# A change to a kernel

A Trainium2 kernel in raw Bass. Each change is traced through the code before it is run; then its result is given, and at the end why.

## The inputs

From the reference program:

~~~python
D_MODEL = 1024
BATCH = 1
SEQ = 256
DEPTH = 1
CTX_LEN = 256
GRID_W = 64
MIX_W = D_MODEL
F_W = MIX_W // 2
F_GROUPS = 4
F_GROUP_W = F_W // F_GROUPS
DN_W = MIX_W - F_W
DN_HEADS = 4
DK = DN_W // DN_HEADS
DV = DN_W // DN_HEADS
QK_W = DN_HEADS * DK
V_W = DN_HEADS * DV
CONV_CH = 2 * QK_W + V_W
W_IN = F_W + CONV_CH + V_W + 4 * DN_HEADS
CONV_K = 3
CHUNK = 64
N_GROUPS = 4
EXPERTS_PER_GROUP = 8
N_EXPERTS = N_GROUPS * EXPERTS_PER_GROUP
TOP_K = 2
D_EXPERT = D_MODEL // 2
MOE_BLOCK = 128
EPS = 1e-6
DEPTH_2 = 2
N_MEM = 256
ROPE_THETA = 500000.0
Q_BLOCK = 128
MLA_HEADS = 8
MLA_NOPE = 64
MLA_ROPE = 32
MLA_V = 64
MLA_Q_LORA = 384
MLA_KV_LORA = 256
SGU_GROUPS = 4
SGU_GROUP_DIM = 64
SGU_WIDTH = SGU_GROUPS * SGU_GROUP_DIM
SGU_CHUNK = 128
DIFF_HEADS = 4
DIFF_QK_DIM = 32
DIFF_V_DIM = 2 * DIFF_QK_DIM
DIFF_ROT = (2 * DIFF_QK_DIM) // 4 // 2
MIX_WIDTH = MLA_HEADS * MLA_V + SGU_WIDTH + DIFF_HEADS * DIFF_V_DIM
P_CQ = MLA_Q_LORA
P_CKV = MLA_KV_LORA
P_KR = MLA_ROPE
def setup_inputs(seed=0):
    out = dict(first_inputs(seed))
    for name, value in second_inputs(seed + 1).items():
        if name != "x":
            out[name + "_2"] = value
    return out
def setup_inputs(seed=0):
    import zlib
    import numpy as np
    out = dict(_drawn_inputs(seed))
    spreads = {}
    factors = {'c_ctx': 3.241,
     'b_mod': 3.002,
     'norm1_g': 4.751,
     'onorm_g': 5.153,
     'norm2_g': 4.104,
     'b_group': 34.559,
     'b_router': 6.402,
     'mla_cq_g_2': 8.0,
     'mla_ckv_g_2': 4.325,
     'diff_lam_k1_2': 3.22,
     'diff_lam_k2_2': 3.563,
     'ffn_conv_b_2': 5.746,
     'sgu_norm_g_2': 3.955,
     'sgu_b_s_2': 4.087,
     'diff_sub_g_2': 3.681}
    for name, (base, spread) in spreads.items():
        noise = np.random.default_rng([zlib.crc32(name.encode()), seed]).standard_normal(out[name].shape)
        drawn = base * np.exp(spread * noise) if base else spread * noise
        out[name] = jnp.asarray(drawn.astype(out[name].dtype))
    for name, factor in factors.items():
        out[name] = (out[name] * factor).astype(out[name].dtype)
    return out
~~~

## The kernel

This version passes the check below. Parts that the changes do not touch are left out, as marked.

~~~python
from contextlib import ExitStack
import concourse.bass as bass
from concourse import mybir
F32 = mybir.dt.float32
I32 = mybir.dt.int32
ALU = mybir.AluOpType
ACT = mybir.ActivationFunctionType
AX = mybir.AxisListType
P = 128
D = 1024
T = 256
TT = T // P
KC = D // P
# ... lines 14 to 19 left out
SLOT = 2048
SLOTS = 12
# ... lines 22 to 27 left out
LAYERS = 2
SLOTN = 64
PAIRS = NEXP // 2
# ... lines 31 to 38 stand in the diff
S_EXP = 6
PAIRED = [k for k in range(2, 1 + 6 * LAYERS) if k % 2 == 0 or k < 6 * LAYERS - 2]
C_FIRST = 2 * P + 16 + N_FREQ
S_PRE = S_MOD_A + S_IN + S_MOD_B + S_OUT
BASE = 4
# ... lines 44 to 48 left out
    at, out = 0, {}
# ... lines 50 to 63 left out
def constants():
    import numpy as np
    c = np.zeros((P, N_CST), np.float32)
    def put(name, a):
        o, n = CST[name]
        c[:, o:o + n] = np.asarray(a, np.float64).reshape(P, n)
# ... lines 70 to 84 left out
    put("invf", np.tile(np.concatenate([f1, f2]), (P, 1)))
    put("first4", np.tile(np.arange(4, 0, -1), (P, 1)))
    put("first8", np.tile(np.arange(8, 0, -1), (P, 1)))
    put("iota", np.tile(np.arange(SLOTN), (P, 1)))
    return c, np.ascontiguousarray(dft, np.float32)
def trunk_kernel(nc, stream, par_d, row_d, cst_d, dft_d, xc_d, mem_d, pos_d, sguw_d, out_d):
    ctx = ExitStack()
    with ctx:
        def sb(name, shape, dt=F32):
            return ctx.enter_context(nc.sbuf_tensor(name, shape, dt))
        def sem(name):
            return ctx.enter_context(nc.semaphore(name))
        ring = sb("ring", [P, SLOTS, SLOT])
        cst = sb("cst", [P, N_CST])
        par = sb("par", [P, N_PAR])
        row = sb("row", [P, N_ROW])
        xT = sb("xT", [P, KC, T])
        small = sb("small", [P, 1600])
# ... lines 103 to 108 stand in the diff
            for d in dims:
                n *= d
            v = t[:, at:at + n]
            if len(dims) == 2:
                v = v.rearrange("p (a b) -> p a b", a=dims[0])
            elif len(dims) == 3:
                v = v.rearrange("p (a b c) -> p a b c", a=dims[0], b=dims[1])
            return v
# ... lines 117 to 135 left out
        def bank(b, *dims):
            n = 1
            for d in dims:
                n *= d
            k = -(-n // 512)
            v = ps[:, b:b + k, :].rearrange("p a b -> p (a b)")[:, 0:n]
            if len(dims) == 2:
                v = v.rearrange("p (a b) -> p a b", a=dims[0])
            elif len(dims) == 3:
                v = v.rearrange("p (a b c) -> p a b c", a=dims[0], b=dims[1])
            return v
        def over(a, shape, axis=1):
            return a.unsqueeze(axis).to_broadcast(shape)
# ... lines 149 to 166 left out
        cvec, rst = S(36), S(TT)
# ... lines 168 to 174 left out
        r1v = S(7, TT)
# ... lines 176 to 182 left out
        def A(at, *dims):
            return view(arena, at, *dims)
# ... lines 185 to 234 left out
        sq = A(2048, KC, T)
# ... lines 236 to 267 left out
        memn, km = [view(ring[:, (BASE + LATE + n) % SLOTS, :], 0, KC, T) for n in range(2)]
        vm = view(ring[:, (BASE + LATE + 2) % SLOTS, :], 0, TT, D)
# ... lines 270 to 288 stand in the diff
        proj_ps, proj_ev = sem("proj_ps"), sem("proj_ev")
        conv_ok, act_ok = sem("conv_ok"), sem("act_ok")
        l2_sq, l2_ps = sem("l2_sq"), sem("l2_ps")
        gate_v, gate_a, gate_ps = sem("gate_v"), sem("gate_a"), sem("gate_ps")
# ... lines 293 to 299 left out
        vt_ok, ks_ps, r_ok, t2_ps, v2_ok, vc_ok, st_ps, s_ok = [
            sem("ch_" + n) for n in ("vtok", "ks", "r", "t", "v2", "v", "st", "s")]
# ... lines 302 to 308 stand in the diff
        y_ps, ylow_ok, tr_ps, yhigh_ok = sem("y_ps"), sem("ylow_ok"), sem("tr_ps"), sem("yhigh_ok")
        hidT_ok, selT_ok = sem("hidT_ok"), sem("selT_ok")
        selw_ps = sem("selw_ps")
        rank_dn = sem("rank_dn")
        full2 = [sem(f"slot_full_late{i}") for i in range(LATE)]
        late_ps, late_ev, memN_ok = sem("late_ps"), sem("late_ev"), sem("memN_ok")
        shB_ok, sh_ps = [sem("shift_" + n) for n in ("in", "ps")]
        xq_ok, xs_ps, xr_ok, xc_ok, hc_ok = [sem("norm_" + n) for n in ("sq", "sum", "root", "x", "h")]
        y_sum, yg_ok = sem("proj_y"), sem("proj_yg")
        xp_ok = sem("norm_pairs")
        cq_ok, cs_ps, cv_ok, sm_ok = sem("cv_sq"), sem("cv_sum"), sem("cv_ok"), sem("small_root")
        free2 = sem("slots_free_late")
# ... lines 321 to 323 left out
        sc_ps, max_ok, exp_ok, p_ok, pt_ps, pt_ev, o2_ps, o2_ev = [
            sem("at_" + n) for n in ("sc", "max", "exp", "p", "pt", "ptev", "o", "oev")]
# ... lines 326 to 331 stand in the diff
            return 12 * l + (u if u < 4 else 4 + (u - 4) // 2 if u < 12 else u - 4)
        def blocks(v):
            v = v.rearrange("p (c h m) -> p h c m", c=KC, h=2)
            return v[:, 0, 0:4], v[:, 0, 4:8], v[:, 1, 0:4], v[:, 1, 4:8]
        def products(b):
            return bank(b, 8, P)
        hs2 = A(6656, 4, 4, P)
        wq = [A(10752, 4, 4, P), A(2048, 4, 4, P)]
        def sums_at(l, part, n):
            return W_SUMS * l + SUMS_AT[part] + n
        def joins_at(l, part, n):
            return W_JOINS * l + JOINS_AT[part] + n
        def y_at(l, part, n):
            return Y_SUMS * l + Y_AT[part] + n
        def win_slot(l):
            return out_slot(l, 0) - 9 - (KV_HEADS[l] + 4) // 2
        def out_slot(l, k):
            return up_slot(l, 0) - (14, 4)[k] - (2 if l + 1 < LAYERS else 0)
        def up_slot(l, i):
            n = KV_START // 2
            for k in range(l + 1):
# ... lines 353 to 359 stand in the diff
        def _(sp):
            sp.dma_start(par[:, 0:N_FIRST], par_d[:, 0:N_FIRST]).then_inc(ld_first, 16)
            sp.dma_start(cst[:, 0:C_FIRST], cst_d[:, 0:C_FIRST]).then_inc(ld_first, 16)
            for n in (0, 1, 2, 3, 4, S_MOD_A, 5, 6, 7):
                sp.dma_start(ring[:, n, :], stream[n]).then_inc(full[n], 16)
            sp.dma_start(cst[:, C_FIRST:], cst_d[:, C_FIRST:]).then_inc(ld_cst, 16)
            sp.dma_start(row[:, :], row_d).then_inc(ld_cst, 16)
            sp.dma_start(ring[:, S_MOD_A + 1, :], stream[S_MOD_A + 1]).then_inc(full[S_MOD_A + 1], 16)
            sp.dma_start(par[:, N_FIRST:], par_d[:, N_FIRST:]).then_inc(ld_par, 16)
            for n in range(S_MOD_A + 2, SLOTS):
                sp.dma_start(ring[:, n, :], stream[n]).then_inc(full[n], 16)
            for n in range(SLOTS, S_PRE):
                sp.wait_ge(free, pre_slot(n) + 1 if n < SLOTS + BASE else n - BASE + 1)
                sp.dma_start(ring[:, pre_slot(n), :], stream[n]).then_inc(full[pre_slot(n)], 16)
            def moe_slot(j):
                return ring[:, (BASE + j) % SLOTS, :]
            for j in range(SLOTS):
                if j < SLOTS - BASE:
                    sp.wait_ge(o_ps, 2)
                else:
                    sp.wait_ge(free, S_PRE - SLOTS + j + 1)
                sp.dma_start(moe_slot(j), stream[S_PRE + j]).then_inc(full[(BASE + j) % SLOTS], 16)
            with sp.Fori(1, PAIRS) as i:
                for j in range(SLOTS):
                    sp.wait_ge(free, i * SLOTS + (S_PRE + j + 1 - SLOTS))
                    sp.dma_start(moe_slot(j), stream[i * SLOTS + (S_PRE + j)]).then_inc(full[(BASE + j) % SLOTS], 16)
            sp.wait_ge(rounds_ok, 1)
            rounds = sp.value_load(rounds_i[0:1, 0:1], min_val=1, max_val=T // SLOTN)
            with sp.If(rounds > 1):
                with sp.Fori(1, rounds) as r:
                    with sp.Fori(0, PAIRS) as i:
                        for j in range(SLOTS):
                            sp.wait_ge(free, r * S_MOE + i * SLOTS + (S_PRE + j + 1 - SLOTS))
                            sp.dma_start(moe_slot(j), stream[i * SLOTS + (S_PRE + j)]).then_inc(full[(BASE + j) % SLOTS], 16)
# ... lines 394 to 396 left out
            for j in range(LATE):
                sp.wait_ge(free, rounds * S_MOE + (S_PRE + j + 1 - SLOTS))
                sp.dma_start(late_slot(j), stream[S_PRE + S_MOE + j]).then_inc(full2[j], 16)
            with sp.Fori(0, n2 // LATE - 1) as r:
                for j in range(LATE):
                    sp.wait_ge(free2, r * LATE + (j + 1))
# ... lines 403 to 419 left out
        def _(pool):
            nc.gpsimd.memset(arena[:, 6144:12960], 0.0).then_inc(zeroed, 1)
            def tt(out, a, b, op=ALU.mult):
                return nc.gpsimd.tensor_tensor(out, a, b, op)
            steps = [0]
            def link(ins):
                steps[0] += 1
                ins.then_inc(pl_step, 1)
                pool.wait_ge(pl_step, steps[0])
# ... lines 429 to 432 left out
            pool.wait_ge(free, SLOTS)
            nc.gpsimd.memset(bB, 0.0)
            nc.gpsimd.memset(bF, 0.0).then_inc(fill_ok, 1)
            for k in range(4):
                pool.wait_ge(exp_ok2, 9 + k)
                tt(gQ[:, k], gQ[:, k], over(C(f"cum{k % 2}"), full_h)).then_inc(gq_ok, 1)
# ... lines 439 to 451 left out
            for s in range(1, 4):
                v = bF[:, 8 * s + 4:8 * s + 8, :]
                tt(v, v, over(beta[:, 1, s ^ 1, :], full_h, 2)).then_inc(fsp_ok, 1)
# ... lines 455 to 463 left out
            def pair_sums(k):
                for c in (2, 4):
                    pool.wait_ge(xq_ok, 8 * k + c + 2)
                    i = tt(sq[:, 0:2, :], sq[:, 0:2, :], sq[:, c:c + 2, :], ALU.add)
# ... lines 468 to 474 stand in the diff
                    mem_gain(memn, 1)
# ... lines 476 to 483 left out
            def link(ins):
                reached(mark(ins))
            return link, mark, reached
        def new_signal(eng):
            counts = {}
            def signal(ins, s, wait=True):
                counts[s.name] = counts.get(s.name, 0) + 1
                ins.then_inc(s, 1)
                if wait:
                    eng.wait_ge(s, counts[s.name])
                return counts[s.name]
            return signal
        @block.tensor
        def _(pe):
# ... lines 498 to 501 left out
            def mm(out, lhsT, rhs, start=True, stop=True, inc=None, tr=False, skip=False):
                if tr:
                    i = nc.tensor.transpose(out, lhsT, rhs)
                else:
                    i = nc.tensor.matmul(out, lhsT, rhs, start=start, stop=stop, skip_group_check=skip)
                if inc is not None:
                    i.then_inc(inc, 1)
                elif pend[0]:
                    i.then_inc(free2 if late[0] else free, pend[0])
                    pend[0] = 0
                return i
            def arrive():
                n = pos[0]
                pos[0] += 1
                if late[0]:
                    pe.wait_ge(full2[n % LATE], 16 * (n // LATE + 1))
                    return BASE + n % LATE
                pe.wait_ge(full[pre_slot(n)], 16 * pre_turn(n))
                return pre_slot(n)
            def release():
                pend[0] += 1
# ... lines 523 to 535 left out
            def job_b(s, src, t0, lo, n, tiles=1, kc=KC, width=None):
                b = job_bank()
                for t in range(tiles):
                    for c in range(kc):
                        last = c == kc - 1
# ... lines 541 to 956 left out
            def gather():
                for c in range(KC):
                    for t in range(TT):
                        mm(bank(0, KC, P)[:, c, :], h2tok[:, t, c * P:c * P + P],
                           sel[:, t].rearrange("p e n -> p (e n)"), t == 0, t == 1,
                           inc=g_ps if c % 4 == 3 and t else None)
# ... lines 963 to 969 left out
            with pe.Fori(0, rounds) as r:
                with pe.Fori(0, PAIRS // 2) as i:
                    for q in range(2):
# ... lines 973 to 977 left out
                        for j in range(4):
# ... lines 979 to 981 left out
                            for c in range(KC):
                                if j == 0 and c % 4 == 0:
                                    pe.wait_ge(hG_ok, at(2, 1 + c // 4))
                                for e in range(2):
                                    last = c == KC - 1
# ... lines 987 to 996 left out
                        for k in range(4):
                            mm(bank(0, 4, P)[:, k, :], hid[:, k * P:k * P + P], ident, tr=True,
                               inc=tr_ps if k == 3 else None)
                        pe.wait_ge(swt_ok, at(1, 1))
                        pe.wait_ge(hG_ok, at(2, 4))
                        for t in range(TT):
                            mm(bank(1, T)[:, t * P:t * P + P], selw[:, t].rearrange("p e n -> p (e n)"), ident, tr=True,
                               inc=selw_ps if t else None)
# ... lines 1005 to 1031 left out
            def late_a(s, half, mov, h_at=None, within=None):
                b = late_bank()
                for c in range(KC):
                    if within and c == 2:
                        within()
                    if h_at is not None:
                        pe.wait_ge(hc_ok, h_at + c + 1)
                    mm(bank(b, T), wA(s, c, half), mov[:, c, :], c == 0, c == KC - 1, late_ps if c == KC - 1 else None)
            def late_b(s, src, toks, lo, n, kc=KC, width=None, within=None):
                b = late_bank()
                for i, t in enumerate(toks):
                    for c in range(kc):
                        if within and c == 2:
                            within()
                        last = c == kc - 1
# ... lines 1047 to 1050 left out
            def mem_kv(l, n, src=memn, wait=None, within=None):
                for _ in range(n):
# ... lines 1053 to 1063 left out
                    if j % 2:
                        release()
            def sums(k):
                for c in (0, 1, 6, 7) if k in PAIRED else range(KC):
                    if k in PAIRED and c < 2:
                        pe.wait_ge(xp_ok, PAIRED.index(k) + 1)
# ... lines 1070 to 1076 stand in the diff
                        one, two = (mov, wt) if flip else (wt, mov)
                        mm(products(b)[:, r, :], one[:, c, :], two[:, c, :], c == 0, c == 3, inc if c == 3 else None)
                product(0, a11, src[:, 0:4, 0:P])
                product(1, a12, src[:, 4:8, 0:P])
                pe.wait_ge(wsum_ok, ready)
# ... lines 1082 to 1087 stand in the diff
                l, o = (k - 2) // 6, (k - 2) % 6 // 2
                assert pos[0] == out_slot(l, o)
                for n in range(4):
                    s = arrive()
                    if n in (1, 2):
                        seven((5, 2)[n - 1], s, src, hs, ws[n - 1], sums_at(l, ("mix", "mem")[o], n + 1), y_sum)
# ... lines 1094 to 1118 left out
            for l in range(LAYERS):
# ... lines 1120 to 1154 left out
                def turn(k):
# ... lines 1156 to 1158 left out
                    if k < 2:
                        for c in range(2):
                            for t in range(TT):
                                mm(bank(b, 2, T)[:, c, t * P:t * P + P],
                                   dt_[:, t, k * 256 + c * P:k * 256 + c * P + P], ident, tr=True,
                                   inc=tq_ps if c and t else None)
                    else:
                        src = qt if k < 6 else kc
                        for hh in range(2):
                            hd = 2 * ((k - 2) % 4) + hh
                            for t in range(TT):
                                mm(bank(b, 2, T)[0:MLA_D, hh, t * P:t * P + P],
                                   src[:, t, hd * MLA_D:hd * MLA_D + MLA_D], ident, tr=True,
                                   inc=tq_ps if hh and t else None)
# ... lines 1173 to 1239 left out
                for t in range(TT):
                    for g in range(4):
                        mm(bank(2, TT * 4, 64)[:, 4 * t + g, :], sguw[:, g, :], zt[:, t, 256 + 64 * g:256 + 64 * g + 64],
                           inc=mix_ps if t and g == 3 else None)
# ... lines 1244 to 1334 left out
                def up_first():
# ... lines 1336 to 1339 left out
                    for w in range(2):
                        s = arrive()
                        for half in range(2):
                            for c in range(KC):
                                last = c == KC - 1
                                if ahead and w + half == 0:
                                    pe.wait_ge(xq_ok, 8 * (n0 + 4) + c + 1)
                                elif half == 0 and w == int(ahead):
                                    pe.wait_ge(hc_ok, h0 + 16 + c + 1)
# ... lines 1349 to 1353 left out
                def up(i):
                    assert pos[0] == up_slot(l, i)
                    for w in range(2):
                        s = arrive()
                        n = joins_at(l, "ffn", 2 * (i - 1) + w)
                        if i > 1:
# ... lines 1360 to 1383 stand in the diff
                    sums(n0 + 5)
        @block.scalar
        def _(act):
# ... lines 1387 to 1390 left out
            signal = new_signal(act)
# ... lines 1392 to 1400 left out
            def squares(dst, src, after=None):
# ... lines 1402 to 1404 left out
                A_(dst, src, ACT.Square).then_inc(sq_ok, 1)
            def evac_squares(y):
                norms[0] += 1
                for j in range(KC):
                    b = take()
                    i = A_(sq[:, j, :], bank(b, T), ACT.Square)
                    if j == KC - 1:
                        i.then_inc(sq_ok, 1)
# ... lines 1413 to 1415 left out
            def norm_root(dst=rs[:, 0:T]):
                act.wait_ge(ss_ps, norms[0])
# ... lines 1418 to 1422 left out
            A_(sqA[:, :, 0:T], ctxT, ACT.Square).then_inc(sq_ok, 1)
# ... lines 1424 to 1611 left out
            A_(memsq, memN, ACT.Square).then_inc(mem_sq, 1)
# ... lines 1613 to 1637 left out
            for i, t in enumerate((1, 0)):
                act.wait_ge(o_ps, i + 1)
                A_(sqo[:, t], bank(t, H1, P), ACT.Square).then_inc(o_sq, 1)
# ... lines 1641 to 1644 left out
            for c in range(KC):
                act.wait_ge(proj_ev, 22 + c)
# ... lines 1647 to 1659 stand in the diff
                with act.Fori(0, PAIRS // 2) as i:
                    for q in range(2):
# ... lines 1662 to 1682 left out
            def x_squares(x_at, g=None):
                for c in range(KC):
                    act.wait_ge(xc_ok, x_at + c + 1)
                    if g is not None:
                        nc.scalar.mul(xg[:, c, :], xT[:, c, :], g[:, c:c + 1])
                    A_(sq[:, c, :], xT[:, c, :], ACT.Square).then_inc(xq_ok, 1)
            def x_root(k):
                act.wait_ge(xs_ps, k + 1)
# ... lines 1691 to 1703 stand in the diff
                    i.then_inc(yg_ok, 1)
            def gap(k, x_at, l):
                x_root(k)
                if l < LAYERS:
                    evac_kv(l, KV_GAP[0] + 1)
                x_squares(x_at, PR(f"ffn_pre{l - 1}") if l == LAYERS else None)
# ... lines 1710 to 1721 left out
            for l in range(LAYERS):
# ... lines 1723 to 1732 left out
                act.wait_ge(cb_ok, joins_at(l, "win", 1))
                A_(sq[:, 0:5, :], cv, ACT.Square).then_inc(cq_ok, 1)
# ... lines 1735 to 1845 left out
                for i in range(FFN_PAIRS):
                    f = FFN_PAIRS * l + i
                    q = i % 2
                    if i == 0:
# ... lines 1850 to 1855 stand in the diff
                            act.wait_ge(cb_ok, joins_at(l, "ffn", 2 * (i - 1) + k // 2 + 1))
                        a = A_(ca[:, q, k, :], cb[:, q, k, :] if i else bank(2 + k // 2, 2, T)[:, k % 2, :], ACT.Identity,
                               bias=PR(f"fbias{l}")[:, ch:ch + 1], scale=PR(f"fconv{l}", 3, 44)[:, 1, ch:ch + 1])
                    a.then_inc(tap_ok, 1)
                    act.wait_ge(conv2_ok, f + 1)
                    A_(ca[:, q, 0:2, :], ca[:, q, 0:2, :], ACT.Gelu_apprx_tanh).then_inc(gelu_ok, 1)
# ... lines 1862 to 1866 left out
            for n in range(2):
                act.wait_ge(xc_ok, 16 + 24 * LAYERS - 4 + 4 * n)
# ... lines 1869 to 1871 left out
        def _(dve):
            V = nc.vector
            link, mark, reached = new_step(dve, v_step)
            signal = new_signal(dve)
            MUL, ADD, SUB, MAX = ALU.mult, ALU.add, ALU.subtract, ALU.max
            def tt(out, a, b, op=MUL):
                return V.tensor_tensor(out, a, b, op)
# ... lines 1879 to 2115 left out
            for t in (1, 0):
                tt(otok[:, t], bank(t, H1, P), over(osum[:, t, :], full_h, 2)).then_inc(tok_ok, 1)
# ... lines 2118 to 2123 left out
            for c in range(KC):
# ... lines 2125 to 2144 left out
                if c > 1:
                    dve.wait_ge(sq_ok, c + 2)
                    i = tt(sq[:, 0, :], sq[:, 0, :], sq[:, c - 1, :], ADD)
                    if c < KC - 1:
                        link(i)
                    else:
# ... lines 2151 to 2157 stand in the diff
                i = stt(logits[:, t, :], bank(7, 76)[:, 4 + 36 * t:40 + 36 * t], rst[:, t:t + 1], cvec)
            link(i)
            def col(v, n):
                return over(v, [P, TT, n], 2)
# ... lines 2162 to 2171 left out
            first_max(r8b, m1, r8a, r8c, "first8", 8)
            link(stt(r8a, r8b, NEG, r8a))
            first_max(r8c, m2, r8a, r8c, "first8", 8)
            link(tt(r8a, r8b, r8c, ADD))
            for t in range(TT):
                i = tt(routed[:, t, :].rearrange("p (g e) -> p g e", g=4), over(r4b[:, t, :], [P, 4, 8], 2),
# ... lines 2178 to 2184 stand in the diff
            def pair(v, at):
                return v[:, :, at].unsqueeze(3).to_broadcast([P, TT, 2, SLOTN])
            iota = C("iota").unsqueeze(1).unsqueeze(1).to_broadcast([P, TT, 2, SLOTN])
            tt(sel, iota, pair(rank_next, slice(0, 2)), ALU.is_equal).then_inc(sel_ok, 1)
# ... lines 2189 to 2194 left out
            signal(V.tensor_copy(rounds_i[:, :], rounds_f[:, 0:1]), rounds_ok)
            def shifted(p, k):
                tt(hG[:, p, 4 * k:4 * k + 4, :], bank(k, 4, P),
                   over(mods[:, 3 * KC + 4 * k:3 * KC + 4 * k + 4, 0], [P, 4, P], 2), ADD).then_inc(hG_ok, 1)
# ... lines 2199 to 2205 stand in the diff
            link(V.reciprocal(w1, w1))
            link(tt(w2, w1, dd))
# ... lines 2208 to 2263 left out
            for l in range(LAYERS):
# ... lines 2265 to 2267 left out
                def token_sums(v, to=hs):
                    b11, b21, b12, b22 = v[:, 0:4, 0:P], v[:, 4:8, 0:P], v[:, 0:4, P:T], v[:, 4:8, P:T]
# ... lines 2270 to 2273 left out
                def weight_sums(n, to):
                    dve.wait_ge(full2[n % LATE], 16 * (n // LATE + 1))
                    a11, a12, a21, a22 = blocks(ring[:, (BASE + n % LATE) % SLOTS, :])
                    link(tt(to[:, 0], a21, a22, ADD))
                    tt(to[:, 2], a11, a21, SUB)
                    link(tt(to[:, 1], to[:, 0], a11, SUB))
                    tt(to[:, 3], a12, to[:, 1], SUB).then_inc(wsum_ok, 1)
                def halves(v):
                    return v.rearrange("p (a t) -> p a t", a=2)
                def join(b, low, high, w):
                    m = products(b)
                    two = [P, 2, P]
                    u = halves(ub[:, w])
                    link(V.tensor_copy(first_p[:, w], m[:, 0, :]))
                    link(tt(low, over(first_p[:, w], two), m[:, 1:3, :], ADD))
                    link(tt(u, over(low[:, 1], two), m[:, 5:7, :], ADD))
                    tt(low[:, 1], u[:, 0], m[:, 3, :], ADD)
                    tt(high, over(u[:, 1], two), m[:, 4:6, :], ADD).then_inc(cb_ok, 1)
# ... lines 2292 to 2314 left out
                def rotate(x1, x2, c, s, o1, o2, t, put=None):
# ... lines 2316 to 2319 left out
                    put = put or (lambda v: v)
# ... lines 2321 to 2417 left out
                def out_sums(v, o):
# ... lines 2419 to 2422 left out
                    for n in range(2):
                        dve.wait_ge(y_sum, y_at(l, ("mix", "mem")[o], n + 2))
# ... lines 2425 to 2430 left out
                dve.wait_ge(hc_ok, 24 * l + 16)
# ... lines 2432 to 2434 left out
                for u in range(12, 16):
                    if u < 14:
                        dve.wait_ge(y_sum, y_at(l, "q", u - 11))
# ... lines 2438 to 2444 left out
                if l + 1 == LAYERS:
                    dve.wait_ge(up_ps, (UP_SUMS + 1) * l + 1)
                    tt(bank(2, 2, T), bank(2, 2, T), over(rs[:, 0:T], [P, 2, T])).then_inc(hc_ok, 1)
                fw = PR(f"fconv{l}", 3, 44)
                def side_taps(i):
                    q = i % 2
                    dve.wait_ge(tap_ok, FFN_PAIRS * l + i + 1)
                    for side in range(2):
                        for k in range(4):
                            ch = 2 * i + k % 2 + 22 * (k // 2)
                            src = cb[:, q, k, :] if i else bank(2 + k // 2, 2, T)[:, k % 2, :]
                            dst = ca[:, q, k, 1:T] if side == 0 else ca[:, q, k, 0:T - 1]
                            src = src[:, 0:T - 1] if side == 0 else src[:, 1:T]
                            ins = stt(dst, src, fw[:, 2 * side, ch:ch + 1], dst)
# ... lines 2459 to 2483 stand in the diff
def tiles(w, n):
    k, m = w.shape
    return w.reshape(k // 128, 128, m // n, n).transpose(2, 1, 0, 3).reshape(m // n, 128, -1)
def kernel(**inputs):
    import numpy as np
    import concourse.bacc as bacc
# ... lines 2490 to 2492 left out
    at = [0]
    def put(t):
        stream[at[0]:at[0] + t.shape[0], :, :t.shape[2]] = t
        at[0] += t.shape[0]
# ... lines 2497 to 2506 left out
        put(np.stack([tiles(w, 512) for w in a["w_down"][0, pair]], 1).reshape(4, P, SLOT))
    put(tiles(a["mem_w_kv_2"][0], 256)[:KV_START // 2])
    for l in range(LAYERS):
# ... lines 2510 to 2513 left out
        win, kv = tiles(wp, 256), tiles(a["mem_w_kv_2"][l], 256)
# ... lines 2515 to 2520 left out
        put(tiles(a["mem_w_q_2"][l], 256))
        put(tiles(a["mem_w_o_2"][l], 256))
        if l + 1 < LAYERS:
            ahead = tiles(a["mem_w_kv_2"][l + 1], 256)
            put(ahead[:2])
        up, down = tiles(a["ffn_w_up_2"][l], 256), a["ffn_w_down_2"][l]
# ... lines 2527 to 2535 stand in the diff
    par = np.zeros((P, N_PAR), np.float32)
# ... lines 2537 to 2570 left out
    arrays = {
        "stream": stream, "par": par, "row": row, "cst": cst, "dft": dft,
        "xc": np.stack([chan(a["ctx"][0]), chan(a["x"][0])]),
        "mem": chan(a["mem_2"][0]),
# ... lines 2575 to 2581 stand in the diff
        args.append(nc.dram_tensor(k, v.shape, mybir.dt.from_np(v.dtype), kind="ExternalInput").ap())
    out = nc.dram_tensor("out_y", (P, KC, T), F32, kind="ExternalOutput").ap()
# ... lines 2584 to 2587 left out
~~~

## The check

Each version is built for the chip and then run in the instruction-level simulator with its race detector on. The run must end, and the outputs must be finite and agree with the reference within bounds. A version can fail by a data race, a semaphore race, a deadlock, NaN or inf, wrong values, a read of memory that it has not written, or a refusal by the build. The simulator fills memory that was never written with NaN and refuses most reads of bytes that still belong to an earlier tile.

## Change 1, to the kernel above

~~~diff
--- before.py
+++ after.py
@@ -31,8 +31,8 @@
 FFN_PAIRS = DFF // 256
 LATE = 9
 UP_SUMS = 2 * (FFN_PAIRS - 1)
-W_SUMS, SUMS_AT = UP_SUMS + 15, {"win": 0, "mix": 5, "q": 8, "mem": 11, "ffn": 14}
-W_JOINS, JOINS_AT = UP_SUMS + 10, {"win": 0, "mix": 4, "q": 6, "mem": 8, "ffn": 10}
+W_SUMS, SUMS_AT = UP_SUMS + 15 + FFN_PAIRS, {"win": 0, "mix": 5, "q": 8, "mem": 11, "ffn": 14}
+W_JOINS, JOINS_AT = UP_SUMS + 14, {"win": 0, "mix": 4, "q": 6, "mem": 8, "ffn": 10, "down": 10 + UP_SUMS}
 Y_SUMS, Y_AT = 18, {"win": 0, "mix": 4, "q": 8, "mem": 10, "ffn": 14}
 KV_START, KV_HEADS, KV_GAP = 4, (8, 4), (1, 2, 1)
 S_MOD_A, S_MOD_B, S_IN, S_OUT = 8, 16, 10, 4
@@ -103,6 +103,7 @@
         ipos = sb("ipos", [P, TT], I32)
         rounds_i = sb("rounds_i", [P, 1], I32)
         arena = sb("arena", [P, 21504])
+        extra = sb("extra", [P, 4096])
         ps = ctx.enter_context(nc.psum_tensor("ps", [P, 8, 512], F32))
         def view(t, at, *dims):
             n = 1
@@ -270,19 +271,23 @@
         qm = A(12800, KC, T)
         cat2, yb2 = A(8704, KC, T), A(6656, KC, T)
         ca = A(8704, 2, 4, T)
-        fT = A(10752, 2, 2, T)
+        f_all = [A(6656 + 512 * i, 2, T) for i in range(4)] + [A(10752 + 512 * i, 2, T) for i in range(2)] \
+            + [view(extra, 512 * i, 2, T) for i in range(5)]
+        f_sums = [view(extra, 2560 + 512 * i, 4, P) for i in range(3)]
         xg = A(8704, KC, T)
         warm = S(1)
         hs = A(11776, 4, 4, P)
         ws = [A(13824 + 2048 * w, 4, 4, P) for w in range(2)]
         cb = A(17920, 2, 4, T)
         ub, first_p = A(19968, 2, T), A(20480, 2, P)
+        wf = [ws[1], A(2048, 4, 4, P), ws[0]]
+        ffn_out = A(17920, KC, T)
         ld_first, ld_par, ld_cst, ld_x, ld_mem, ld_dft, ld_sgu, out_done = [
             sem(n) for n in ("ld_first", "ld_par", "ld_cst", "ld_x", "ld_mem", "ld_dft", "ld_sgu", "out_done")]
         full = [sem(f"slot_full{i}") for i in range(SLOTS)]
         free = sem("slots_free")
         v_step, a_step, zeroed = sem("v_step"), sem("a_step"), sem("zeroed")
-        sq_ok, ss_ps, x_ok = sem("sq_ok"), sem("ss_ps"), sem("x_ok")
+        sq_ok, ss_ps = sem("sq_ok"), sem("ss_ps")
         root_ok = sem("root_ok")
         first_v, first_a, mod_ps, mods_ok = sem("first_v"), sem("first_a"), sem("mod_ps"), sem("mods_ok")
         modrow_ok, modt_ps = sem("modrow_ok"), sem("modt_ps")
@@ -302,7 +307,6 @@
         aq_ok, qe_ok = sem("q_aq"), sem("q_e")
         o_ps, o_sq, osum_ok, o_ok = [
             sem("o_" + n) for n in ("ps", "sq", "sum", "ok")]
-        rt_v, rt_a = sem("rt_v"), sem("rt_a")
         gu_ps, sg_ok, hid_ok, moe_ps = sem("gu_ps"), sem("sg_ok"), sem("hid_ok"), sem("moe_ps")
         tok_ps, rank_ps, zeros_ok, rounds_ok = sem("tok_ps"), sem("rank_ps"), sem("zeros_ok"), sem("rounds_ok")
         sel_ok, swt_ok, g_ps, hG_ok = sem("sel_ok"), sem("swt_ok"), sem("g_ps"), sem("hG_ok")
@@ -326,6 +330,7 @@
         ln_ok, mix_ps, ob_ok = sem("ln_ok"), sem("mix_ps"), sem("ob_ok")
         ot_ok = sem("ot_ok")
         memn_ok = sem("memn_ok")
+        dn_ps, third_ok = sem("ffn_down"), sem("ffn_third")
         up_ps, tap_ok, conv2_ok, gelu_ok, f_ok, wsum_ok, cb_ok = [
             sem("ffn_" + n) for n in ("up", "tap", "conv", "gelu", "f", "sums", "joined")]
         def outs_at(l, u):
@@ -353,7 +358,21 @@
                 n += 23 + (KV_HEADS[k] + 4) // 2 + (2 if k + 1 < LAYERS else 0)
                 if k < l:
                     n += 3 * FFN_PAIRS + 2
-            return n + (3 * i - 1 if i else 0)
+            return n + 2 * i
+        def ffn_slot(l, n):
+            return up_slot(l, 1) + n
+        def down_blocks(v):
+            v = v.rearrange("p (k h q m) -> p h k q m", k=2, h=2, q=4)
+            return v[:, 0, 0], v[:, 0, 1], v[:, 1, 0], v[:, 1, 1]
+        def ffn_blocks(l, n):
+            slot = ring[:, (BASE + ffn_slot(l, n) % LATE) % SLOTS, :]
+            return (blocks if n < UP_SUMS else down_blocks)(slot)
+        def up_done(l, n):
+            return (UP_SUMS + 1) * l + n + 2 + l // (LAYERS - 1)
+        def down_done(l, i):
+            return (FFN_PAIRS - 2) * l + i + 1
+        def third_at(l, n):
+            return (UP_SUMS + FFN_PAIRS) * l + n + 1
         turn_bank = (1, 3, 4, 1)
         block = ctx.enter_context(nc.Block())
         @block.sync
@@ -468,7 +487,33 @@
                     if c == 2:
                         link(i)
                 i.then_inc(xp_ok, 1)
+            def ffn(l):
+                def third(n):
+                    j = ffn_slot(l, n)
+                    pool.wait_ge(full2[j % LATE], 16 * (j // LATE + 1))
+                    if n == 0:
+                        pool.wait_ge(hc_ok, 24 * l + 24)
+                    elif 3 <= n < UP_SUMS + 3:
+                        pool.wait_ge(up_ps, up_done(l, n - 3))
+                    elif n >= UP_SUMS + 3:
+                        pool.wait_ge(dn_ps, down_done(l, n - UP_SUMS - 3))
+                    a11, a12, a21, a22 = ffn_blocks(l, n)
+                    tt(wf[n % 3][:, 2], a11, a21, ALU.subtract).then_inc(third_ok, 1)
+                for n in range(3):
+                    third(n)
+                for i in range(FFN_PAIRS):
+                    if i:
+                        third(2 * i + 1)
+                        third(2 * i + 2)
+                    f = FFN_PAIRS * l + i
+                    pool.wait_ge(gelu_ok, f + 1)
+                    pool.wait_ge(conv2_ok, f + 1)
+                    tt(f_all[i], ca[:, i % 2, 0:2, :], ca[:, i % 2, 2:4, :]).then_inc(f_ok, 1)
+                for n in range(UP_SUMS + 3, UP_SUMS + FFN_PAIRS):
+                    third(n)
             for k in PAIRED:
+                if k % 6 == 0:
+                    ffn(k // 6 - 1)
                 pair_sums(k)
                 if k == 3:
                     pool.wait_ge(late_ps, LATE_JOBS["kv_end0"])
@@ -1070,7 +1115,7 @@
                     else:
                         pe.wait_ge(xq_ok, 8 * k + c + 1)
                     mm(bank(3, T), ones, sq[:, c, :], c == 0, c == KC - 1, xs_ps if c == KC - 1 else None)
-            def seven(b, s, src, hsum, wsum, ready, done, flip=False):
+            def seven(b, s, src, hsum, wsum, ready, done, flip=False, third=None):
                 a11, a12, a21, a22 = blocks(ring[:, s % SLOTS, :])
                 def product(r, wt, mov, inc=None):
                     for c in range(4):
@@ -1082,6 +1127,8 @@
                 product(4, a22, hsum[:, 3])
                 product(5, wsum[:, 0], hsum[:, 0])
                 product(2, wsum[:, 1], hsum[:, 1])
+                if third is not None:
+                    pe.wait_ge(third_ok, third)
                 product(6, wsum[:, 2], hsum[:, 2])
                 product(3, wsum[:, 3], src[:, 4:8, P:T], done)
             def out_proj(k, src, chunk_ready):
@@ -1360,24 +1407,46 @@
                             pe.wait_ge(cb_ok, n - 1)
                         elif w:
                             pe.wait_ge(conv2_ok, FFN_PAIRS * l + 1)
-                        seven(2 * w, s, h, hs, ws[w], sums_at(l, "ffn", 2 * (i - 1) + w + 2), up_ps)
+                        at = 2 * (i - 1) + w
+                        seven(2 * w, s, h, hs, wf[at % 3], sums_at(l, "ffn", at + 2), up_ps, third=third_at(l, at))
                         release()
-                def down(i):
-                    f = FFN_PAIRS * l + i
-                    s = arrive()
-                    pe.wait_ge(f_ok, f + 1)
-                    for o in range(KC):
-                        for k in range(2):
-                            mm(bank(4 + o // 2, 2, T)[:, o % 2, :],
-                               ring[:, s % SLOTS, k * 1024 + o * P:k * 1024 + o * P + P], fT[:, i % 2, k, :],
-                               i == 0 and k == 0 and o % 2 == 0, False, skip=True,
-                               inc=y_sum if i == FFN_PAIRS - 1 and k and o % 2 else None)
-                    release()
+                def down(steps):
+                    slots = [arrive() for _ in steps]
+                    for i, s in zip(steps, slots):
+                        assert BASE + (ffn_slot(l, UP_SUMS + i)) % LATE == s
+                    tail = len(steps) > 1
+                    order = (2, 3, 0, 1) if steps[0] == 0 else range(4)
+                    def product(i, s, r, p):
+                        at = UP_SUMS + i
+                        a11, a12, a21, a22 = down_blocks(ring[:, s % SLOTS, :])
+                        f, fs, w = f_all[i], f_sums[i % 3], wf[at % 3]
+                        wt, mov = {0: (a11, f[:, 0, 0:P]), 1: (a12, f[:, 1, 0:P]), 2: (w[:, 1], fs[:, 1]),
+                                   3: (w[:, 3], f[:, 1, P:T]), 4: (a22, fs[:, 3]), 5: (w[:, 0], fs[:, 0]),
+                                   6: (w[:, 2], fs[:, 2])}[r]
+                        last = r == 3 and (tail or p == order[3])
+                        mm(products(2 * p)[:, r, :], wt[:, p, :], mov, i == 0 and r in (0, 4), False, skip=True,
+                           inc=None if not last else dn_ps if not tail else y_sum if i == steps[-1] else None)
+                    def sums_ready(i):
+                        pe.wait_ge(wsum_ok, sums_at(l, "ffn", UP_SUMS + i + 2))
+                        pe.wait_ge(third_ok, third_at(l, UP_SUMS + i))
+                    for i in steps:
+                        pe.wait_ge(f_ok, FFN_PAIRS * l + i + 1)
+                        sums_ready(i)
+                    for p in order:
+                        if steps[0] == 0 and p < 2:
+                            pe.wait_ge(cb_ok, joins_at(l, "ffn", UP_SUMS - 1 + p))
+                        for i, s in zip(steps, slots):
+                            for r in (0, 1, 4, 5, 2, 6, 3):
+                                product(i, s, r, p)
+                    for _ in steps:
+                        release()
                 up_first()
-                for i in range(FFN_PAIRS):
-                    if i + 1 < FFN_PAIRS:
-                        up(i + 1)
-                    down(i)
+                for i in range(1, FFN_PAIRS):
+                    up(i)
+                for i in range(FFN_PAIRS - 2):
+                    down([i])
+                down([FFN_PAIRS - 2, FFN_PAIRS - 1])
+                pe.wait_ge(cb_ok, joins_at(l, "down", 1))
                 if l + 1 < LAYERS:
                     gap(n0 + 5, l + 1)
                 else:
@@ -1647,13 +1716,13 @@
                 A_(sq[:, c, :], xT[:, c, :], ACT.Square).then_inc(sq_ok, 1)
             act.wait_ge(ss_ps, 2)
             root(rst, bank(7, TT), D).then_inc(root_ok, 1)
-            act.wait_ge(x_ok, 1)
+            act.wait_ge(gate_v, 4)
             for t in range(TT):
                 act.wait_ge(tok_ps, t + 1)
                 A_(h2tok[:, t, :], bank(3 + 2 * t, D), ACT.Copy, scale=rst[:, t:t + 1]).then_inc(norm_ok, 1)
-            act.wait_ge(rt_v, 1)
+            act.wait_ge(gate_v, 5)
             A_(r4a, r4a, ACT.Exp)
-            A_(r1v[:, 2], r1v[:, 2], ACT.Exp).then_inc(rt_a, 1)
+            A_(r1v[:, 2], r1v[:, 2], ACT.Exp).then_inc(gate_a, 1)
             act.wait_ge(rounds_ok, 1)
             rounds = act.value_load(rounds_i[0:1, 0:1], min_val=1, max_val=T // SLOTN)
             with act.Fori(0, rounds) as r:
@@ -1691,13 +1760,22 @@
                 root(rs[:, 0:T], bank(3, T), D).then_inc(xr_ok, 1)
             def y_squares(m, y, g):
                 A_(warm, C("ones")[:, 0:1], ACT.Sqrt)
+                if m % 3 == 2:
+                    for p in range(4):
+                        act.wait_ge(cb_ok, joins_at(m // 3, "down", p + 1))
+                        A_(sq[:, 2 * p:2 * p + 2, :], ffn_out.rearrange("p (h q) t -> p q h t", h=2)[:, p], ACT.Square)\
+                            .then_inc(xq_ok, 2)
+                        for c in (p, p + 4):
+                            i = nc.scalar.mul(y[:, c, :], ffn_out[:, c, :], g[:, c:c + 1])
+                        i.then_inc(yg_ok, 1)
+                    return
                 for n in range(4):
-                    joined = n in (1, 2) and m % 3 < 2
+                    joined = n in (1, 2)
                     out = cb[:, 0, 2 * n - 2:2 * n, :] if joined else bank(4 + n, 2, T)
                     if joined:
                         act.wait_ge(cb_ok, joins_at(m // 3, ("mix", "mem")[m % 3], n))
                     else:
-                        act.wait_ge(y_sum, y_at(m // 3, ("mix", "mem", "ffn")[m % 3], n + 1))
+                        act.wait_ge(y_sum, y_at(m // 3, ("mix", "mem")[m % 3], n + 1))
                     A_(sq[:, 2 * n:2 * n + 2, :], out, ACT.Square).then_inc(xq_ok, 2)
                     for c in (2 * n, 2 * n + 1):
                         i = nc.scalar.mul(y[:, c, :], out[:, c % 2, :], g[:, c:c + 1])
@@ -1850,6 +1928,8 @@
                         act.wait_ge(up_ps, (UP_SUMS + 1) * l + 1 + l // (LAYERS - 1))
                         if l + 1 == LAYERS:
                             act.wait_ge(hc_ok, 24 * LAYERS + 1)
+                    elif i > 1:
+                        act.wait_ge(f_ok, f - 1)
                     for k in range(4):
                         ch = 2 * i + k % 2 + 22 * (k // 2)
                         if i and k % 2 == 0:
@@ -2151,7 +2231,7 @@
                         i.then_inc(ha_ok, 1)
             dve.wait_ge(root_ok, roots[0] + 1)
             roots[0] += 1
-            signal(V.reciprocal(rst, rst), x_ok)
+            signal(V.reciprocal(rst, rst), gate_v)
             m, den, m1, m2, w1, w2, dd = r1v[:, 0], r1v[:, 1], r1v[:, 3], r1v[:, 4], r1v[:, 5], r1v[:, 6], r1v[:, 2]
             lg, le = logits[:, :, 0:4], logits[:, :, 4:36]
             for t in range(TT):
@@ -2178,7 +2258,7 @@
                        over(r8a[:, t, :], [P, 4, 8]))
             signal(i, zeros_ok)
             link(tt(r4a, lg, col(m, 4), SUB))
-            signal(tt(dd, m2, m1, SUB), rt_v)
+            signal(tt(dd, m2, m1, SUB), gate_v)
             dve.wait_ge(rank_ps, 1)
             link(tt(rank, bank(2, 96)[:, 0:64].rearrange("p (t e) -> p t e", t=TT), routed))
             link(ts(rank, rank, -1.0, ADD))
@@ -2199,7 +2279,7 @@
             for k in range(2):
                 dve.wait_ge(g_ps, 1 + k)
                 shifted(0, k)
-            dve.wait_ge(rt_a, 1)
+            dve.wait_ge(gate_a, 4)
             link(V.tensor_reduce(den, r4a, axis=AX.X, op=ADD))
             link(ts(w1, dd, 1.0, ADD))
             link(tt(w1, w1, den))
@@ -2459,25 +2539,41 @@
                         if side == 0:
                             link(ins)
                     signal(ins, conv2_ok, False)
+                def slot_sums(n):
+                    j = ffn_slot(l, n)
+                    if n >= UP_SUMS + 3:
+                        dve.wait_ge(dn_ps, down_done(l, n - UP_SUMS - 3))
+                    if n >= UP_SUMS:
+                        i = n - UP_SUMS
+                        dve.wait_ge(f_ok, FFN_PAIRS * l + i + 1)
+                        v, to = f_all[i], f_sums[i % 3]
+                        b11, b21, b12, b22 = v[:, 0, 0:P], v[:, 1, 0:P], v[:, 0, P:T], v[:, 1, P:T]
+                        link(tt(to[:, 0], b12, b11, SUB))
+                        tt(to[:, 2], b22, b12, SUB)
+                        link(tt(to[:, 1], b22, to[:, 0], SUB))
+                        tt(to[:, 3], b21, to[:, 1], SUB)
+                    dve.wait_ge(full2[j % LATE], 16 * (j // LATE + 1))
+                    a11, a12, a21, a22 = ffn_blocks(l, n)
+                    to = wf[n % 3]
+                    link(tt(to[:, 0], a21, a22, ADD))
+                    link(tt(to[:, 1], to[:, 0], a11, SUB))
+                    tt(to[:, 3], a12, to[:, 1], SUB).then_inc(wsum_ok, 1)
                 dve.wait_ge(hc_ok, 24 * l + 24)
                 token_sums(h)
-                for w in range(2):
-                    weight_sums(up_slot(l, 1) + w, ws[w])
+                for n in range(3):
+                    slot_sums(n)
                 for i in range(FFN_PAIRS):
-                    f = FFN_PAIRS * l + i
-                    more = 0 < i < FFN_PAIRS - 1
                     if i:
                         for w in range(2):
-                            dve.wait_ge(up_ps, (UP_SUMS + 1) * l + 2 * i + w + l // (LAYERS - 1))
+                            dve.wait_ge(up_ps, up_done(l, 2 * (i - 1) + w))
                             join(2 * w, halves(cb[:, i % 2, 2 * w, :]), halves(cb[:, i % 2, 2 * w + 1, :]), w)
-                    if more:
-                        weight_sums(up_slot(l, i + 1), ws[0])
+                            slot_sums(2 * i + 1 + w)
                     side_taps(i)
-                    if more:
-                        weight_sums(up_slot(l, i + 1) + 1, ws[1])
-                    dve.wait_ge(gelu_ok, f + 1)
-                    dve.wait_ge(conv2_ok, f + 1)
-                    tt(fT[:, i % 2], ca[:, i % 2, 0:2, :], ca[:, i % 2, 2:4, :]).then_inc(f_ok, 1)
+                for n in range(UP_SUMS + 3, UP_SUMS + FFN_PAIRS):
+                    slot_sums(n)
+                for p in range(4):
+                    dve.wait_ge(y_sum, y_at(l, "ffn", p + 1))
+                    join(2 * p, halves(ffn_out[:, p, :]), halves(ffn_out[:, p + 4, :]), p % 2)
                 add_scaled(yb, n0 + 5, 3 * l + 2)
 def rows_of(v, k):
     return v.reshape(-1, k, 128).transpose(2, 0, 1).reshape(128, -1)
@@ -2527,9 +2623,7 @@
         down = down.reshape(FFN_PAIRS, 2, P, D).transpose(0, 2, 1, 3).reshape(FFN_PAIRS, P, 2 * D)
         for i in range(FFN_PAIRS):
             put(np.stack([up[i], up[FFN_PAIRS + i]]))
-            if i:
-                put(down[i - 1:i])
-        put(down[FFN_PAIRS - 1:])
+        put(down)
         if l + 1 < LAYERS:
             put(ahead[2:4])
     assert at[0] == S_ALL
@@ -2575,7 +2669,7 @@
         "pos": a["positions_2"].reshape(TT, P).T,
         "sguw": a["sgu_w_s_2"].transpose(0, 3, 1, 2),
     }
-    nc = bacc.Bacc("TRN2", target_bir_lowering=False, num_devices=1)
+    nc = bacc.Bacc("TRN2", target_bir_lowering=False, num_devices=1, dynamic_dma_scratch_size=1024)
     args = []
     arrays = {"in_" + k: np.ascontiguousarray(v) for k, v in arrays.items()}
     for k, v in arrays.items():
~~~

### Trace

**Step 1. Hunks in order.**
- Constants: `W_SUMS`, `W_JOINS`, and the new entry `JOINS_AT["down"]`.
- `extra`: a new SBUF buffer of 4096 floats per partition.
- `f_all`, `f_sums`, `wf`, `ffn_out`: views of arena and `extra`; `fT` goes.
- Semaphores: `x_ok`, `rt_v`, `rt_a` fold into `gate_v` and `gate_a`; `dn_ps` and `third_ok` are new.
- Slot helpers: all up slots now precede the down slots.
- Pool: `ffn(l)` computes one weight difference per slot and the gated product.
- PE: `seven` gains `third`; `down` uses seven products in banks 0-7.
- ACT: `y_squares` reads `ffn_out`; taps gain an `f_ok` wait.
- DVE: `slot_sums`, and four final joins.
- Host: stream order, and a DMA scratch of 1024.

**Step 2. Sizes and counts.** `fconv` has 44 channels, so `FFN_PAIRS` = 11 and `UP_SUMS` = 20. `f_all` has 4 + 2 + 5 = 11 entries. `extra` holds 5·512 + 3·512 = 4096, exactly full. Sums per layer are 14 before the FFN, 1 for `token_sums`, and 31 from `slot_sums`, giving 46 = 20+15+11. Joins are 10+20+4 = 34. Thirds are n = 0..2, 3..22 for i = 1..10, and 23..30: 31 in all, matching `third_at`. `dn_ps` rises once for each of i = 0..8, so 9 per layer, matching `FFN_PAIRS - 2`. `y_sum` rises four times in the tail, keeping `Y_SUMS` = 18. The counts agree.

**Step 3. Does the stream match the slots?** The host puts 11 up slots of each pair (22), then 11 downs. `up_slot` returns `n + 2 * i`, and `ffn_slot(l, 20)` is 22 past the first up slot. Layer length stays 33, so later positions do not move.

**Step 4. Is the down product algebra right?** `down_blocks` gives a11 = (k0, h0), a12 = (k1, h0), a21 = (k0, h1), a22 = (k1, h1), each [128,4,128]. With b11 = `f[:, 0, 0:P]` and b21 = `f[:, 1, 0:P]`, the sums are T1 = b12−b11, T2 = b22−T1, and `to[:, 3]` = b21−T2. The join forms m0+m1, then m0+m2+m5+m3, m0+m2+m6+m4 and m0+m2+m6+m5, which are C11, C12, C21, C22. Everything is linear, so accumulating seven products over i before one join is valid. Output chunk p is low, p+4 high, as `ffn_out[:, p + 4, :]` says.

**Step 5. PSUM accumulation flags.** `products(2 * p)` covers two banks, r = 0..3 in the first and 4..6 in the second. The order is 0,1,4,5,2,6,3, and start is set for i = 0 at r = 0 and r = 4. The Trainium skill's PSUM page says that `first_mm` clears the whole bank's bits and that later columns then overwrite. So r = 1, 2, 3 overwrite first and add for i ≥ 1. No second start hits a bank later, so no sum is lost.

**Step 6. Can `down(0)` overwrite banks the up joins still read?** Order (2,3,0,1) starts in banks 4-7, unused by `up`. Before p = 0 the wait is up join 19 (index 18, banks 0-1); before p = 1 it is join 20 (banks 2-3). Both are the right reader. The first products therefore follow the reads.

**Step 7. `wf` reuse.** First trip: n = 0,1,2 written after `hc_ok`. Middle: i = 5, w = 0 gives n = 11, and DVE waits for `up_done(l, 8)`, the reader of `wf[2]` three back; Pool waits on the same value for n−3. Last: n = 30 waits `down_done(l, 7)`, reader n = 27. DVE writes parts 0,1,3 and Pool part 2. PE waits `wsum_ok` and `third_ok` before use. `f_sums[i % 3]` is rewritten behind the same `dn_ps`.

**Step 8. Does `wf[1]` at 2048 collide with `sq`?** At the start, `sq` was read by the norm sums, which precede h and `hc_ok`. At the end ACT writes `sq` after `y_sum` 1 and a join. The tail uses at = 29 and 30, that is `wf[2]` and `wf[0]`; the last user of `wf[1]` is `down(8)`, earlier in PE's order. MATMULs complete in program order, the skill's TensorE page says, so the bytes are free.

**Step 9. `ca`, `cb`, `f_all`.** Pool reads `ca[:, i % 2]` after `gelu_ok` and `conv2_ok`. ACT rewrites it at i+2 behind `f_ok` ≥ f−1, which counts pair i−2 of the current trip. `ffn_out` is `cb`: its first write follows `y_sum`, hence every `f_ok`, hence every tap. `f_all[4..5]` ends at 11776, where `hs` starts. Pool touches only SBUF, as GpSimd must.

**Step 10. Deadlock?** `up(i)` needs third 2i−1 at most, issued in Pool trip i−1 before that trip's gelu wait. Sums 20, 21, 22 need only `f_ok` 1, 2, 3. Down 3 needs sums 23, which need `dn_ps` 1 from `down(0)`. The tail's slot 30 replaces slot 21, freed at `down(2)`'s first matmul; nine slots suffice. DMA for a reused slot follows PE's release, and PE has waited for both readers. In `PAIRED`, `ffn(0)` runs after `pair_sums(5)` and before 6, `ffn(1)` before 12. No cycle appears.

**Step 11. After the tail.** PE waits only for down join 1 before `gap`. Is bank 3 overwritten early by `sums`? For k = 6 and 12 its first matmul waits `xp_ok`; Pool's pair sum waits for six squares, so joins 1-3 are done, bank 3's join 2 among them. The banks of `mem_kv` in `gap` come from `late_bank`, left out; they cannot be judged.

**Step 12. `yg_ok` with chunks p and p+4.** `add_scaled` is left out. It needs the root; ACT issues `x_root` after all eight muls on its FIFO, and the last mul increments `yg_ok`. A chunk-order mismatch needs DVE to run before the root, which no printed line shows.

**Step 13. Folded semaphores.** ACT waits `gate_v` 4, then 5, and DVE `gate_a` 4. This needs exactly three earlier increments of each; those lines are left out. The order of the two new `gate_v` signals on DVE matches the waits.

**Step 14. Space.** Ring, arena, `extra`, `xT` and `small` take 98304+86016+16384+8192+6400 = 215296 bytes. The sizes of `cst`, `par` and `row` are left out, so the total cannot be formed; the scratch reduction frees 15 KiB of the 16 KiB added, and no Pool DMA is printed.

**Step 15. Weighing.** No printed line leads to a fault. The riskiest new access is ACT's reuse of `sq` and PE's reuse of bank 3 after the tail, closed by `act.wait_ge(cb_ok, joins_at(m // 3, "down", p + 1))` and the `xp_ok` wait. The residual doubt is `late_bank` in `gap`, which would give a race, and space. The forecast is a pass.

Verdict before the run: it passes the check (chance of passing: 73 in 100).

### Result

The version passed the check. It also gave the right result on a Trainium2 chip.

## Why change 1 passed

A near version failed with a data race:

~~~text
PsumBankConflict: PSUM bank conflict (core 0): PE WRITE(ps) and the earlier DVE READ(ps) both use PSUM bank 0, partitions 0-31, and nothing orders them: the earlier instruction is DVE instruction #1151 and engine PE is only synchronized with DVE instructions through #1132.
Prior Instruction I-10152 : DVE TensorTensor wait:S[v_step]>=497 out=[dt.float32@arena_set+18048:[[21504, 128], [1, 128]]] in=[dt.float32@arena_set+19968:[[21504, 128], [1, 128]], dt.float32@ps_set+384:[[4096, 128], [1, 128]]] op=AluOpType.add 
[cut]
~~~

From that version to this one (the hunks that bear on the fault; 2 others are left out):

~~~diff
--- before.py
+++ after.py
@@ -283,5 +283,4 @@
         wf = [ws[1], A(2048, 4, 4, P), ws[0]]
         ffn_out = A(17920, KC, T)
-        down_bank = (0, 1, 2, 4, 5, 6, 7)
         ld_first, ld_par, ld_cst, ld_x, ld_mem, ld_dft, ld_sgu, out_done = [
             sem(n) for n in ("ld_first", "ld_par", "ld_cst", "ld_x", "ld_mem", "ld_dft", "ld_sgu", "out_done")]
@@ -1417,4 +1416,5 @@
                         assert BASE + (ffn_slot(l, UP_SUMS + i)) % LATE == s
                     tail = len(steps) > 1
+                    order = (2, 3, 0, 1) if steps[0] == 0 else range(4)
                     def product(i, s, r, p):
                         at = UP_SUMS + i
@@ -1424,6 +1424,6 @@
                                    3: (w[:, 3], f[:, 1, P:T]), 4: (a22, fs[:, 3]), 5: (w[:, 0], fs[:, 0]),
                                    6: (w[:, 2], fs[:, 2])}[r]
-                        last = r == 2 and (tail or p == 3)
-                        mm(ps[:, down_bank[r], p * P:p * P + P], wt[:, p, :], mov, i == 0 and p == 0, False, skip=True,
+                        last = r == 3 and (tail or p == order[3])
+                        mm(products(2 * p)[:, r, :], wt[:, p, :], mov, i == 0 and r in (0, 4), False, skip=True,
                            inc=None if not last else dn_ps if not tail else y_sum if i == steps[-1] else None)
                     def sums_ready(i):
@@ -1432,19 +1432,10 @@
                     for i in steps:
                         pe.wait_ge(f_ok, FFN_PAIRS * l + i + 1)
-                    if tail:
-                        for i in steps:
-                            sums_ready(i)
-                        for p in range(4):
-                            for i, s in zip(steps, slots):
-                                for r in (0, 1, 4, 5, 6, 3, 2):
-                                    product(i, s, r, p)
-                    else:
-                        i, s = steps[0], slots[0]
-                        for r in (0, 1, 4, 5, 6, 3, 2):
-                            if r == 4:
-                                sums_ready(i)
-                            if r == 2 and i == 0:
-                                pe.wait_ge(cb_ok, joins_at(l, "ffn", UP_SUMS))
-                            for p in range(4):
+                        sums_ready(i)
+                    for p in order:
+                        if steps[0] == 0 and p < 2:
+                            pe.wait_ge(cb_ok, joins_at(l, "ffn", UP_SUMS - 1 + p))
+                        for i, s in zip(steps, slots):
+                            for r in (0, 1, 4, 5, 2, 6, 3):
                                 product(i, s, r, p)
                     for _ in steps:
~~~

The place most easily broken is `down(0)` starting while DVE still reads the last up joins out of banks 0 to 3. PE has waited there only for earlier joins: with `pe.wait_ge(cb_ok, n - 1)`, `up(10)` covers up joins of index 16 and 17, not 18 and 19.

The near version shows the hazard. Its message names both sides: PE writes bank 0 while DVE reads `ps_set+384`, with output `arena_set+18048`. That fits `tt(low[:, 1], u[:, 0], m[:, 3, :], ADD)` on `cb[:, 0, 0, :]`, likely the up join of index 18. There `down_bank` put product r = 0 in bank 0, and `pe.wait_ge(cb_ok, joins_at(l, "ffn", UP_SUMS))` came only at r = 2, after that write.

In the passing version `order` takes p = 2, 3 first, in banks 4 to 7, which `up` does not use. Before p = 0 and p = 1 stands `pe.wait_ge(cb_ok, joins_at(l, "ffn", UP_SUMS - 1 + p))`: counts 29 and 30 for layer 0, the joins of banks 0-1 and 2-3.

The deciding rule, that two engines may not use one bank and quadrant unordered, is in the message and in the Trainium skill's PSUM page. The near version on a chip: not run.

The trace in hindsight. The forecast was right. Step 6 decided it: it named the banks, the joins and the wait that the near version had too late. Two steps are false in a word. Step 3 says "Layer length stays 33"; 33 is the FFN's part of the stream, 22 up and 11 down slots, and a layer has more slots, as `up_slot` shows. Step 10 says "Sums 20, 21, 22 need only `f_ok` 1, 2, 3"; in `slot_sums` order they also follow `up_done` 17, 18 and 19, besides the slot DMAs. The cycle check still holds, since `up(9)` and `up(10)` precede `down(0)` on PE. Steps 11 (`late_bank`), 12 (`add_scaled`), 13 (earlier `gate_v` and `gate_a` counts) and 14 (other buffers) rested on left-out lines; the pass settles them for the simulator, and the reported chip run gave the right result.

To carry over. When products move into PSUM banks that an earlier stage still evacuates, check that the wait for the last reader of each bank stands before the first matmul into that bank, not before a later one.
